# A change to a kernel

A Trainium2 kernel in Tile for eight cores. Each change is traced through the code before it is run; then its result is given, and at the end why.

## The inputs

From the reference program:

~~~python
D_MODEL = 1024
BATCH = 1
SEQ = 1024
DEPTH = 1
CHUNK = 64
N_META = 16
N_PAD = CHUNK - N_META
WINDOW = 128
WINDOW_CHUNKS = WINDOW // CHUNK
HEAD_DIM = 64
N_Q_HEADS = 8
N_KV_HEADS = 2
Q_PER_KV = N_Q_HEADS // N_KV_HEADS
ATTN_WIDTH = N_Q_HEADS * HEAD_DIM
KV_WIDTH = N_KV_HEADS * HEAD_DIM
POOL_WIDTH = D_MODEL // 2
POOL_WINDOWS = (2, 4, 8, 16)
N_POOL_GROUPS = len(POOL_WINDOWS)
POOL_GROUP = POOL_WIDTH // N_POOL_GROUPS
MAX_POOL = max(POOL_WINDOWS)
N_BRANCHES = 2
IN_WIDTH = ATTN_WIDTH + 2 * KV_WIDTH + POOL_WIDTH + N_BRANCHES * D_MODEL
REL_BUCKETS = 32
REL_MAX_DIST = 128
N_GROUPS = 4
EXPERTS_PER_GROUP = 4
N_EXPERTS = N_GROUPS * EXPERTS_PER_GROUP
TOP_K_INNER = 2
D_EXPERT = 256
EPS = 1e-6
NEG_INF = -1e30
kernel_name = "hybrid_swa_sink_pool_hmoe_block"
_drawn_inputs = setup_float32
def setup_float32(seed: int = 0) -> dict:
    key = jax.random.key(0)
    ks = jax.random.split(key, 21)
    nrm = lambda k, shape, s: jax.random.normal(k, shape, jnp.float32) * s
    return {
        "x": nrm(ks[0], (BATCH, SEQ, D_MODEL), 1.0),
        "meta_tokens": nrm(ks[1], (N_META, D_MODEL), 1.0),
        "rel_bias": nrm(ks[2], (REL_BUCKETS, N_Q_HEADS), 0.5),
        "attn_norm_g": 1.0 + nrm(ks[3], (DEPTH, D_MODEL), 0.05),
        "w_in": nrm(ks[4], (DEPTH, D_MODEL, IN_WIDTH), D_MODEL ** -0.5),
        "b_in": nrm(ks[5], (DEPTH, IN_WIDTH), 0.02),
        "sinks": nrm(ks[6], (DEPTH, N_Q_HEADS), 1.0),
        "pool_w": nrm(ks[7], (DEPTH, N_POOL_GROUPS, POOL_GROUP, POOL_GROUP), POOL_GROUP ** -0.5),
        "pool_scale": 1.0 + nrm(ks[8], (DEPTH, POOL_WIDTH), 0.1),
        "w_attn_out": nrm(ks[9], (DEPTH, ATTN_WIDTH, D_MODEL), ATTN_WIDTH ** -0.5),
        "w_pool_out": nrm(ks[10], (DEPTH, POOL_WIDTH, D_MODEL), POOL_WIDTH ** -0.5),
        "w_o": nrm(ks[11], (DEPTH, D_MODEL, D_MODEL), D_MODEL ** -0.5),
        "ffn_norm_g": 1.0 + nrm(ks[12], (DEPTH, D_MODEL), 0.05),
        "w_router_group": nrm(ks[13], (DEPTH, D_MODEL, N_GROUPS), D_MODEL ** -0.5),
        "b_router_group": nrm(ks[14], (DEPTH, N_GROUPS), 0.01),
        "w_router_expert": nrm(ks[15], (DEPTH, D_MODEL, N_EXPERTS), D_MODEL ** -0.5),
        "b_router_expert": nrm(ks[16], (DEPTH, N_GROUPS, EXPERTS_PER_GROUP), 0.01),
        "w_gate": nrm(ks[17], (DEPTH, N_EXPERTS, D_MODEL, D_EXPERT), D_MODEL ** -0.5),
        "w_up": nrm(ks[18], (DEPTH, N_EXPERTS, D_MODEL, D_EXPERT), D_MODEL ** -0.5),
        "w_down": nrm(ks[19], (DEPTH, N_EXPERTS, D_EXPERT, D_MODEL), D_EXPERT ** -0.5),
        "final_norm_g": 1.0 + nrm(ks[20], (D_MODEL,), 0.05),
    }
def setup_float32(seed=0):
    import zlib
    import numpy as np
    out = dict(_drawn_inputs(seed))
    spreads = {}
    factors = {'b_in': 2.845, 'sinks': 8.0, 'b_router_group': 5.399, 'b_router_expert': 6.189}
    for name, (base, spread) in spreads.items():
        noise = np.random.default_rng([zlib.crc32(name.encode()), seed]).standard_normal(out[name].shape)
        drawn = base * np.exp(spread * noise) if base else spread * noise
        out[name] = jnp.asarray(drawn.astype(out[name].dtype))
    for name, factor in factors.items():
        out[name] = (out[name] * factor).astype(out[name].dtype)
    return out
def setup_inputs():
    return {k: jnp.asarray(v).astype(jnp.bfloat16) for k, v in setup_float32(0).items()}
~~~

## The kernel

This version passes the check below.

~~~python
import numpy as np
import ml_dtypes
import concourse.bass as bass
from concourse import mybir
from concourse.libnrt import PhysicalAddress, get_dma_mask_from_physical, logical_to_physical_core_id
BF = mybir.dt.bfloat16
F32 = mybir.dt.float32
U32 = mybir.dt.uint32
ACT = mybir.ActivationFunctionType
ALU = mybir.AluOpType
AX = mybir.AxisListType
GROUPS = [list(range(8))]
CAP = 32
LIM = CAP
MORE = min(256 // (LIM + 1), 16)
NEG = -1.0e30
EPS = 1e-6
TINY = 2.0 ** -64
D = 1024
def input_shard_spec():
    return {}
def _bucket(rel):
    n = abs(rel)
    f = n if n < 8 else 7 + sum(n >= t for t in (8, 12, 16, 23, 32, 46, 64, 91))
    return f + (16 if rel > 0 else 0)
FW = 191 + 2 * 79
def _bias_onehots():
    tab = np.zeros((8, 32, FW), np.float32)
    for r in range(8):
        for m in range(191):
            tab[r, _bucket(m - 127), m] = 1.0
        for half in range(2):
            for m in range(79):
                tab[r, _bucket(m - 15 - 64 * (2 * r + 1 + half)), 191 + 79 * half + m] = 1.0
    return tab.astype(ml_dtypes.bfloat16)
def _consts():
    c = np.zeros((128, 457), np.float32)
    c[:, 440:456] = 4 + np.arange(16)[None, :] // 4
    c[:, 456] = 1.0
    c[:, 0:128] = np.eye(128)
    c[:, 128:256] = np.triu(np.ones((128, 128)), 1) - 64.0 * np.eye(128)
    c[:, 256:256 + CAP] = np.arange(CAP)[None, :] - 64.0
    c[:, 256 + LIM:256 + CAP] = 1000.0
    c[:, 288:304] = np.arange(16)[None, :]
    c[:, 304:312] = (np.arange(128)[:, None] // 16) == np.arange(8)[None, :]
    for p in range(128):
        c[p, 312 + (p // 64) * 64 + 63 - p % 64] = 1.0
    return c.astype(ml_dtypes.bfloat16)
def kernel(tc, ins, outs):
    nc = tc.nc
    out = outs[0]
    V, S, G, T = nc.vector, nc.scalar, nc.gpsimd, nc.tensor
    cst_d = nc.inline_tensor(_consts(), name="cst_tab")
    oh_d = nc.inline_tensor(_bias_onehots(), name="oh_tab")
    flag = np.zeros((8, 128, 2), np.float32)
    flag[0, :, 0] = 1.0
    flag[0, :, 1] = NEG
    flag_d = nc.inline_tensor(flag.astype(ml_dtypes.bfloat16), name="flag_tab")
    pid = nc.sync.partition_id()
    with tc.sbuf_pool(name="wp", bufs=1) as wp, tc.sbuf_pool(name="sb", bufs=1) as sb, \
            tc.tile_pool(name="dr", bufs=1, space=bass.MemoryType.DRAM) as dr, \
            tc.psum_pool(name="pp", bufs=8) as pp:
        p1_cm = tc.sbuf_pool(name="p1", bufs=1)
        p1 = p1_cm.__enter__()
        def ps(name):
            return pp.tile([128, 512], F32, name=name, tag="ps")
        def psb(name):
            return pp.tile([128, 1024], BF, name=name, tag="ps")
        def st(shape, dt, name, **kw):
            return sb.tile(shape, dt, name=name, **kw)
        def s1(shape, dt, name, **kw):
            return p1.tile(shape, dt, name=name, **kw)
        cst = st([128, 457], BF, "cst")
        ident = cst[:, 0:128]
        utri = cst[:, 128:256]
        iotac = cst[:, 256:288]
        iota16 = cst[:, 288:304]
        hmask = cst[:, 304:312]
        flip = cst[:, 312:440]
        igrp = cst[:, 440:456]
        onec = cst[:, 456:457]
        xa = st([128, D], BF, "xa")
        xb = st([80, D], BF, "xb", tag="xb")
        win_v = ins["w_in"][0].rearrange("(p k) n -> p k n", k=8)
        wqkv = wp.tile([128, 8, 768], BF, name="wqkv", tag="w_a")
        wpool = wp.tile([128, 8, 512], BF, name="wpool", tag="w_b")
        wg1 = p1.tile([128, 8, 1024], BF, name="wg1")
        wg2 = p1.tile([128, 8, 1024], BF, name="wg2")
        wao = p1.tile([128, 4, D], BF, name="wao")
        wpo = p1.tile([128, 4, D], BF, name="wpo")
        wo = wp.tile([128, 8, D], BF, name="wo")
        wde = wp.tile([128, 2, 2, D], BF, name="wde")
        oh = s1([32, FW], BF, "oh")
        relb = st([32, 8], BF, "relb")
        brow = s1([1, 3328], BF, "brow")
        rb = st([128, 20], BF, "rb")
        ag = st([128, 8], BF, "ag")
        fl = st([128, 2], BF, "fl")
        pw = s1([128, 4, 128], BF, "pw")
        x2 = ins["x"][0]
        prow = st([1, 2588], BF, "prow")
        wr = st([128, 8, 20], BF, "wr")
        wrg = s1([128, 8, 4], BF, "wrg")
        wre = s1([128, 8, 16], BF, "wre")
        xs = [st([128, 8, 4, CAP], BF, "xs%d" % q) for q in range(4)]
        xr = [st([128, 8, 4, CAP], BF, "xr%d" % q) for q in range(4)]
        yr = [[st([128, D], BF, "yr%d%d" % (j, t)) for t in range(2)] for j in range(2)]
        ys = [[st([128, D], BF, "ys%d%d" % (j, t)) for t in range(2)] for j in range(2)]
        every = [st([128, 7, 512], BF, "every%d" % n) for n in range(2)]
        S.dma_start(out=cst[:], in_=cst_d[:, :])
        S.dma_start(out=xb[0:16, :], in_=ins["meta_tokens"][:, :])
        S.dma_start(out=ag[:], in_=ins["attn_norm_g"][0].rearrange("(p k) -> p k", k=8))
        S.dma_start(out=brow[:], in_=ins["b_in"][:, :])
        S.dma_start(out=prow[:, 0:1024], in_=ins["ffn_norm_g"][:, :])
        nc.sync.dma_start(out=xa[:], in_=x2[bass.ds(pid * 128, 128), :])
        nc.sync.dma_start(out=xb[16:80, :], in_=x2[bass.ds(((pid + 7) % 8) * 128 + 64, 64), :])
        nc.sync.dma_start(out=wqkv[:, :, 512:768], in_=win_v[:, :, 512:768])
        nc.sync.dma_start(out=oh[:], in_=oh_d[bass.ds(pid, 1), :, :].rearrange("o b n -> (o b) n"))
        nc.sync.dma_start(out=relb[:], in_=ins["rel_bias"][:, :])
        nc.sync.dma_start(out=fl[:], in_=flag_d[bass.ds(pid, 1), :, :].rearrange("o b n -> (o b) n"))
        nc.sync.dma_start(out=wqkv[:, :, 0:512], in_=win_v[:, :, 0:512])
        E = mybir.EngineType
        order = tc.manual_schedule(engines={E.PE, E.Activation, E.DVE, E.Pool, E.SP})
        order.__enter__()
        zt = st([128, 512], BF, "zt")
        V.memset(zt[:], 0.0)
        ones = st([1, 208], BF, "ones")
        V.memset(ones[:], 1.0)
        mhalf = st([128, 1], F32, "mhalf")
        V.memset(mhalf[:], -0.5)
        for q in range(2):
            V.memset(every[q][:].rearrange("p r f -> p (r f)").bitcast(U32), 0)
        def warm(name, n):
            wu = ps(name)
            for i in range(n):
                T.matmul(wu[:], lhsT=zt[:, 0:128], rhs=zt[:], start=True, stop=True)
        warm("wu0", 9)
        cols = {}
        for nm, lo in (("vps", 640), ("kps", 512)):
            cols[nm] = ps(nm)
            T.matmul(cols[nm][:, 0:208], lhsT=brow[:, lo:lo + 128], rhs=ones[:], start=True, stop=False, skip_group_check=True)
        qps0 = ps("qps0")
        for i in range(2):
            T.matmul(qps0[:, 128 * i:128 * i + 128], lhsT=brow[:, 128 * i:128 * i + 128], rhs=ones[:, 0:128], start=True, stop=False,
                     skip_group_check=True)
        warm("wu00", 5)
        sq2 = st([128, D], BF, "sq2")
        hg = st([128, D], BF, "hg")
        sq, sqb = sq2, hg[0:80, :]
        uT = s1([128, 8, 208], BF, "uT")
        ssa = st([128, 1], F32, "ssa")
        ssb = st([80, 1], F32, "ssb")
        rna = st([128, 1], F32, "rna")
        rnb = st([80, 1], F32, "rnb")
        xna = s1([128, D], BF, "xna")
        xnb = s1([80, D], BF, "xnb")
        ag32 = st([128, 8], F32, "ag32")
        V.tensor_scalar(ag32[:], ag[:], 32.0, None, ALU.mult)
        S.activation(sq[:], xa[:], ACT.Square, accum_out=ssa[:])
        G.dma_start(out=prow[:, 1556:1564], in_=ins["sinks"][:, :])
        G.dma_start(out=prow[:, 1536:1540], in_=ins["b_router_group"][:, :])
        G.dma_start(out=prow[:, 1540:1556], in_=ins["b_router_expert"][:, :, :].rearrange("o g e -> o (g e)"))
        G.dma_start(out=prow[:, 1024:1536], in_=ins["pool_scale"][:, :])
        G.tensor_scalar(rna[:], ssa[:], EPS * D, None, ALU.add)
        G.tensor_tensor(rna[:], rna[:], mhalf[:], ALU.pow)
        V.tensor_scalar(xna[:], xa[:], rna[:], None, ALU.mult)
        S.activation(sqb, xb[:], ACT.Square, accum_out=ssb[:])
        G.tensor_scalar(rnb[:], ssb[:], EPS * D, None, ALU.add)
        G.tensor_tensor(rnb[:], rnb[:], mhalf[0:80, :], ALU.pow)
        G.dma_start(out=prow[:, 1564:2588], in_=ins["final_norm_g"][:].unsqueeze(0))
        flf = st([128, 2], F32, "flf")
        flm = st([128, 1], F32, "flm")
        G.tensor_copy(flf[:], fl[:])
        G.tensor_scalar(flm[:], fl[:, 0:1], -1.0, 1.0, ALU.mult, ALU.add)
        btab = s1([128, 8, 145], BF, "btab")
        fps = ps("fps")
        T.matmul(fps[0:8, 0:FW], lhsT=relb[:], rhs=oh[:], start=True, stop=True)
        fsb = s1([8, FW], BF, "fsb")
        S.copy(fsb[:], fps[0:8, 0:FW])
        fdr = dr.tile([8, FW], BF, name="fdr")
        nc.sync.dma_start(out=wpool[:], in_=win_v[:, :, 768:1280])
        nc.sync.dma_start(out=fdr[:], in_=fsb[:])
        nc.sync.dma_start(out=pw[:], in_=ins["pool_w"][0].rearrange("g c e -> c g e"))
        nc.sync.dma_start(out=wg1[:, :, 0:512], in_=win_v[:, :, 1280:1792])
        fa = fdr[:]
        for hf in range(2):
            rows = slice(64 * hf, 64 * hf + 64)
            nc.sync.dma_start(out=btab[rows, :, 0:16],
                              in_=bass.AP(fa.tensor, fa.offset + 191 + 79 * hf, [[1, 64], [FW, 8], [1, 16]]))
        nc.sync.dma_start(out=btab[0:64, :, 16:144], in_=bass.AP(fa.tensor, fa.offset, [[1, 64], [FW, 8], [1, 128]]))
        nc.sync.dma_start(out=wg1[:, :, 512:1024], in_=win_v[:, :, 1792:2304])
        nc.sync.dma_start(out=wao[:], in_=ins["w_attn_out"][0].rearrange("(t p) n -> p t n", p=128))
        nc.sync.dma_start(out=wg2[:, :, 0:512], in_=win_v[:, :, 2304:2816])
        nc.sync.dma_start(out=wpo[:], in_=ins["w_pool_out"][0].rearrange("(t p) n -> p t n", p=128))
        nc.sync.dma_start(out=wg2[:, :, 512:1024], in_=win_v[:, :, 2816:3328])
        wo_v = ins["w_o"][0].rearrange("(k p) n -> p k n", p=128)
        for k0, k1 in ((0, 4), (4, 6), (6, 8)):
            nc.sync.dma_start(out=wo[:, k0:k1], in_=wo_v[:, k0:k1])
        nc.sync.dma_start(out=wrg[:], in_=ins["w_router_group"][0].rearrange("(k p) n -> p k n", p=128))
        nc.sync.dma_start(out=wre[:], in_=ins["w_router_expert"][0].rearrange("(k p) n -> p k n", p=128))
        pt = {}
        def turn_x(nm, xn, n):
            pt[nm] = [psb("pt%s%d" % (nm, q)) for q in range(2)]
            xv = xn[:].rearrange("t (p k) -> t k p", k=8)
            for k in range(8):
                T.transpose(pt[nm][k // 4][:, k % 4 * n:(k % 4 + 1) * n], xv[:, k, :], ident[0:n, 0:n])
        def put_u(nm, n, lo, q):
            ks = slice(4 * q, 4 * q + 4)
            V.tensor_tensor(uT[:, ks, lo:lo + n], pt[nm][q][:, 0:4 * n].rearrange("p (k t) -> p k t", k=4),
                            ag32[:, ks].unsqueeze(2).to_broadcast([128, 4, n]), ALU.mult)
        fg = sb.tile([128, D], BF, name="fg")
        bpf = []
        def spread_fg(q):
            bpf.append(ps("bpf"))
            T.matmul(bpf[q][:], lhsT=ones[:, 0:128], rhs=prow[:, 512 * q:512 * q + 512], start=True, stop=True)
        turn_x("a", xna, 128)
        spread_fg(0)
        warm("wu1", 1)
        V.tensor_scalar(xnb[:], xb[:], rnb[:], None, ALU.mult)
        put_u("a", 128, 80, 0)
        for k in range(4, 8):
            S.mul(uT[:, k, 80:208], pt["a"][1][:, (k - 4) * 128:(k - 3) * 128], ag32[:, k:k + 1])
        turn_x("b", xnb, 80)
        spread_fg(1)
        warm("wu2", 2)
        put_u("b", 80, 0, 0)
        put_u("b", 80, 0, 1)
        for q in range(2):
            S.mul(fg[:, 512 * q:512 * q + 512], bpf[q][:], 32.0)
        hd = s1([128, 8, 16], BF, "hd")
        hd2 = s1([128, 8, 16], BF, "hd2")
        uTp = s1([128, 8, 16], BF, "uTp")
        G.tensor_scalar(hd[:], uT[:, :, 0:16], flf[:, 0:1], None, ALU.mult)
        G.tensor_scalar(hd2[:], uT[:, :, 64:80], flm[:], None, ALU.mult)
        G.tensor_tensor(uTp[:], hd[:], hd2[:], ALU.add)
        def spread(dst, src, n, mul):
            bp = ps("bp")
            T.matmul(bp[:, 0:n], lhsT=ones[:, 0:128], rhs=src, start=True, stop=True)
            S.mul(dst, bp[:, 0:n], mul)
        def column(name, lo):
            o = cols[name]
            for k in range(8):
                T.matmul(o[:, 0:208], lhsT=wqkv[:, k, lo:lo + 128], rhs=uT[:, k, :], start=False, stop=(k == 7), skip_group_check=True)
            return o
        vps = column("vps", 640)
        kps = column("kps", 512)
        vT = s1([128, 208], BF, "vT")
        vTm = s1([128, 8, 16], BF, "vTm")
        S.copy(vT[:], vps[:, 0:208])
        G.tensor_copy(vTm[:], vT[:, 0:16].unsqueeze(1).to_broadcast([128, 8, 16]))
        kT = s1([128, 208], BF, "kT")
        kTs = s1([128, 208], BF, "kTs")
        V.tensor_copy(kT[:], kps[:, 0:208])
        S.copy(kTs[0:64, :], kps[64:128, 0:208])
        S.copy(kTs[64:128, :], kps[0:64, 0:208])
        qT = s1([128, 4, 128], BF, "qT")
        for i in range(4):
            if i % 2 == 0:
                qps = ps("qps2") if i else qps0
            o = qps[:, i % 2 * 128:i % 2 * 128 + 128]
            for k in range(8):
                T.matmul(o, lhsT=wqkv[:, k, 128 * i:128 * i + 128], rhs=uT[:, k, 80:208], start=(i >= 2 and k == 0), stop=(i < 2 and k == 7),
                         skip_group_check=True)
            if i >= 2:
                T.matmul(o, lhsT=brow[:, 128 * i:128 * i + 128], rhs=ones[:, 0:128], start=False, stop=True, skip_group_check=True)
            if i % 2:
                S.mul(qT[:, i - 1:i + 1], qps[:, 0:256].rearrange("p (i t) -> p i t", i=2), 0.125)
        sps = ps("sps")
        T.matmul(sps[:, 0:28], lhsT=ones[:, 0:128], rhs=prow[:, 1536:1564], start=True, stop=True)
        for g in range(4):
            T.matmul(sps[:, 32 + g:33 + g], lhsT=prow[:, 1024 + 128 * g:1152 + 128 * g], rhs=ones[:, 0:1],
                     start=True, stop=True, skip_group_check=True)
        pscol = st([128, 4], F32, "pscol")
        V.tensor_copy(rb[:, 0:4], sps[:, 0:4])
        V.tensor_scalar(rb[:, 4:20], sps[:, 4:20], TINY, None, ALU.mult)
        V.tensor_scalar(pscol[:], sps[:, 32:36], 0.5, None, ALU.mult)
        V.tensor_copy(btab[:, :, 144:145], sps[:, 20:28].unsqueeze(2))
        vwp = psb("vwp")
        for c in range(2):
            T.transpose(vwp[:, 128 * c:128 * c + 128], vT[:, 16 + 64 * c:144 + 64 * c], ident)
        T.transpose(vwp[:, 256:384], vTm[:].rearrange("p a b -> p (a b)"), ident)
        vw = s1([128, 2, 128], BF, "vw")
        V.tensor_copy(vw[:], vwp[:, 0:256].rearrange("p (c n) -> p c n", c=2))
        vmb = s1([128, 8, 64], BF, "vmb")
        for g in range(2):
            V.tensor_tensor(vmb[:, 4 * g:4 * g + 4, :],
                            vwp[:, 256 + 64 * g:320 + 64 * g].unsqueeze(1).to_broadcast([128, 4, 64]),
                            hmask[:, 4 * g:4 * g + 4].unsqueeze(2).to_broadcast([128, 4, 64]), ALU.mult)
        dT = s1([128, 4, 128], BF, "dT")
        pooled = []
        def pool_in(g):
            pps = ps("pps%d" % g)
            for k in range(8):
                T.matmul(pps[:, 16:144], lhsT=wpool[:, k, 128 * g:128 * g + 128], rhs=uT[:, k, 80:208], start=(k == 0), stop=(k == 7),
                         skip_group_check=True)
            for k in range(8):
                T.matmul(pps[:, 0:16], lhsT=wpool[:, k, 128 * g:128 * g + 128], rhs=uTp[:, k, :], start=(k == 0), stop=(k == 7),
                         skip_group_check=True)
            p0 = s1([128, 144], F32, "pool%d_0" % g)
            (S.copy if g % 2 else V.tensor_copy)(p0[:], pps[:, 0:144])
            cur, sh = p0, 1
            while sh < 2 << g:
                nx = s1([128, 144], F32, "pool%d_%d" % (g, sh))
                lo = 2 * sh - 1
                G.tensor_tensor(nx[:, lo:144], cur[:, lo:144], cur[:, lo - sh:144 - sh], ALU.add)
                cur, sh = nx, sh * 2
            pooled.append((cur, p0))
        for g in range(4):
            pool_in(g)
        th = {}
        def gate(br, n):
            wg = (wg1, wg2)[br]
            gp = ps("gp%d%d" % (br, n))
            for k in range(8):
                T.matmul(gp[:], lhsT=uT[:, k, 80:208], rhs=wg[:, k, 512 * n:512 * n + 512], start=(k == 0), stop=False)
            lo = 1280 + 1024 * br + 512 * n
            T.matmul(gp[:], lhsT=ones[:, 0:128], rhs=brow[:, lo:lo + 512], start=False, stop=True)
            t_ = s1([128, 512], F32, "th%d%d" % (br, n), tag="th", bufs=3)
            S.activation(t_[:], gp[:], ACT.Tanh, scale=0.5)
            th[br, n] = t_
        S.copy(btab[64:128, :, 16:80], btab[0:64, :, 16:80])
        V.tensor_copy(btab[64:128, :, 80:144], btab[0:64, :, 80:144])
        V.tensor_scalar(btab[0:64, :, 16:80], btab[0:64, :, 16:80], flf[0:64, 1:2], None, ALU.add)
        gate(0, 0)
        pe = s1([128, 8, 145], BF, "pe")
        nmx = st([128, 8], F32, "nmx")
        ssum = st([128, 8], F32, "ssum")
        rs = st([128, 8], F32, "rs")
        pn = s1([128, 8, 128], BF, "pn")
        pm = s1([128, 8, 16], BF, "pm")
        rsv = rs[:].rearrange("p (g s) -> p g s", g=2)
        ssv = ssum[:].rearrange("p (g s) -> p g s", g=2)
        def normalise(g):
            gs = slice(4 * g, 4 * g + 4)
            V.reciprocal(rsv[:, g], ssv[:, g])
            V.tensor_tensor(pn[:, gs], pe[:, gs, 16:144], rs[:, gs].unsqueeze(2).to_broadcast([128, 4, 128]), ALU.mult)
            V.tensor_tensor(pm[:, gs], pe[:, gs, 0:16], rs[:, gs].unsqueeze(2).to_broadcast([128, 4, 16]), ALU.mult)
        for b in range(4):
            g, s = b // 2, b % 2
            h0 = 4 * g + s
            kk = kT if s == g else kTs
            rw = slice(64 * s, 64 * s + 64)
            sp = ps("sp%d" % b)
            T.matmul(sp[:, 0:290], lhsT=flip, rhs=btab[:, h0:h0 + 3:2, :], start=True, stop=False, skip_group_check=True)
            for hh in range(2):
                for c in range(2):
                    lq = qT[rw, 2 * g + hh, 64 * c:64 * c + 64]
                    rows = slice(64 * c, 64 * c + 64)
                    b0 = hh * 145
                    last = hh == 1 and c == 1
                    T.matmul(sp[rows, b0:b0 + 16], lhsT=lq, rhs=kk[rw, 0:16], start=False, stop=False, skip_group_check=True)
                    T.matmul(sp[rows, b0 + 16:b0 + 144], lhsT=lq, rhs=kk[rw, 16 + 64 * c:144 + 64 * c],
                             start=False, stop=last, skip_group_check=True)
            V.tensor_reduce(nmx[:, h0:h0 + 3:2], sp[:, 0:290].rearrange("p (h c) -> p h c", h=2), AX.X, ALU.max, negate=True)
            for hh in range(2):
                h = h0 + 2 * hh
                S.activation(pe[:, h, :], sp[:, hh * 145:(hh + 1) * 145], ACT.Exp, bias=nmx[:, h:h + 1], accum_out=ssum[:, h:h + 1])
        normalise(0)
        for g in range(2):
            cur, p0 = pooled[g]
            V.scalar_tensor_tensor(dT[:, g, :], cur[:, 16:144], 1.0 / (2 << g), p0[:, 16:144], ALU.mult, ALU.subtract)
        normalise(1)
        for g in range(2, 4):
            cur, p0 = pooled[g]
            V.scalar_tensor_tensor(dT[:, g, :], cur[:, 16:144], 1.0 / (2 << g), p0[:, 16:144], ALU.mult, ALU.subtract)
        gate(0, 1)
        ptb_ps = [psb("ptb0"), psb("ptb1")]
        ptm_ps = psb("ptm")
        ptm = s1([128, 128], BF, "ptm_s")
        ptb = s1([128, 8, 128], BF, "ptb_s")
        for h in range(8):
            T.transpose(ptb_ps[h // 4][:, h % 4 * 128:h % 4 * 128 + 128], pn[:, h, :], ident)
        T.transpose(ptm_ps[:, 0:128], pm[:].rearrange("p h j -> p (h j)"), ident)
        S.copy(ptb[:, 0:4], ptb_ps[0][:, 0:512].rearrange("p (h q) -> p h q", h=4))
        V.tensor_copy(ptb[:, 4:8], ptb_ps[1][:, 0:512].rearrange("p (h q) -> p h q", h=4))
        V.tensor_copy(ptm[:], ptm_ps[:, 0:128])
        yps = ps("yps")
        for g in range(4):
            T.matmul(yps[:, 128 * g:128 * g + 128], lhsT=pw[:, g, :], rhs=dT[:, g, :], start=True, stop=True)
        yT = s1([128, 4, 128], BF, "yT")
        V.tensor_tensor(yT[:], yps[:].rearrange("p (g t) -> p g t", g=4), pscol[:].unsqueeze(2).to_broadcast([128, 4, 128]), ALU.mult)
        aps = ps("aps")
        for h in range(8):
            t, s, g = h // 2, h % 2, h // 4
            for c in range(2):
                o = aps[64 * s:64 * s + 64, t * 128 + 64 * c:t * 128 + 64 * c + 64]
                T.matmul(o, lhsT=vw[:, c, 64 * g:64 * g + 64], rhs=ptb[:, h, 64 * c:64 * c + 64], start=True, stop=False, skip_group_check=True)
                T.matmul(o, lhsT=vmb[:, h, :], rhs=ptm[:, 64 * c:64 * c + 64], start=False, stop=True, skip_group_check=True)
        aT = s1([128, 4, 128], BF, "aT")
        S.mul(aT[:], aps[:].rearrange("p (t q) -> p t q", t=4), 0.5)
        mx = {}
        def proj(br, n):
            wz, act_in = ((wao, aT), (wpo, yT))[br]
            zp = ps("zp%d%d" % (br, n))
            for t in range(4):
                T.matmul(zp[:], lhsT=act_in[:, t, :], rhs=wz[:, t, 512 * n:512 * n + 512], start=(t == 0), stop=(t == 3))
            m_ = th[br, n]
            V.scalar_tensor_tensor(m_[:], m_[:], 1.0, zp[:], ALU.add, ALU.mult)
            mx[br, n] = m_
        mT = s1([128, 8, 128], BF, "mT")
        mb = s1([128, D], BF, "mb")
        def mix(n):
            sl = slice(512 * n, 512 * n + 512)
            V.tensor_tensor(mb[:, sl], mx[0, n][:], mx[1, n][:], ALU.add)
        def turn(n):
            m = psb("mtp%d" % n)
            for k in range(4):
                T.transpose(m[:, 128 * k:128 * k + 128], mb[:, 512 * n + 128 * k:512 * n + 128 * k + 128], ident)
            (V.tensor_copy if n else S.copy)(mT[:, 4 * n:4 * n + 4, :], m[:, 0:512].rearrange("p (k t) -> p k t", k=4))
        hps = [ps("hp0"), ps("hp1")]
        def resid(n, k0, k1):
            hp = hps[n]
            sl = slice(512 * n, 512 * n + 512)
            for k in range(k0, k1):
                T.matmul(hp[:], lhsT=mT[:, k, :], rhs=wo[:, k, sl], start=(k == 0), stop=(k == 7), skip_group_check=True)
        gate(1, 0)
        proj(0, 0)
        proj(0, 1)
        proj(1, 0)
        mix(0)
        gate(1, 1)
        turn(0)
        proj(1, 1)
        mix(1)
        resid(0, 0, 4)
        resid(1, 0, 4)
        turn(1)
        for n in range(2):
            T.matmul(hps[n][:], lhsT=ident, rhs=xa[:, 512 * n:512 * n + 512], start=False, stop=False, skip_group_check=True)
        wge = wp.tile([128, 2, 8, 256], BF, name="wge", tag="w_b")
        wue = wp.tile([128, 2, 8, 256], BF, name="wue", tag="w_a")
        for j in range(2):
            ex = bass.ds(pid * 2 + j, 1)
            nc.sync.dma_start(out=wge[:, j], in_=ins["w_gate"][0, ex].rearrange("o (k p) f -> p (o k) f", p=128))
            nc.sync.dma_start(out=wue[:, j], in_=ins["w_up"][0, ex].rearrange("o (k p) f -> p (o k) f", p=128))
            nc.sync.dma_start(out=wde[:, j], in_=ins["w_down"][0, ex].rearrange("o (t p) n -> p (o t) n", p=128))
        order.__exit__(None, None, None)
        order = tc.manual_schedule(engines={E.PE, E.Activation, E.DVE})
        order.__enter__()
        ss2 = st([128, 2], F32, "ss2")
        resid(0, 4, 6)
        resid(1, 4, 6)
        resid(0, 6, 8)
        resid(1, 6, 8)
        p1_cm.__exit__(None, None, None)
        p2_cm = tc.sbuf_pool(name="p2", bufs=1, reuse_waits="tile")
        p2 = p2_cm.__enter__()
        def st(shape, dt, name, **kw):
            return p2.tile(shape, dt, name=name, **kw)
        u2p = [psb("u2p0"), psb("u2p1")]
        u2T = st([128, 8, 128], BF, "u2T")
        def norm_in(n):
            sl = slice(512 * n, 512 * n + 512)
            V.tensor_tensor(hg[:, sl], hps[n][:], fg[:, sl], ALU.mult)
            for k in range(4):
                T.transpose(u2p[n][:, k * 128:(k + 1) * 128], hg[:, 512 * n + k * 128:512 * n + (k + 1) * 128], ident)
        def square(n):
            sl = slice(512 * n, 512 * n + 512)
            S.activation(sq2[:, sl], hps[n][:], ACT.Square, accum_out=ss2[:, n:n + 1])
        def u2turn(n, copy):
            copy(u2T[:, 4 * n:4 * n + 4], u2p[n][:, 0:512].rearrange("p (k t) -> p k t", k=4))
        norm_in(0)
        square(0)
        norm_in(1)
        square(1)
        u2turn(0, V.tensor_copy)
        G.tensor_copy(wr[:, :, 0:4], wrg[:])
        G.tensor_scalar(wr[:, :, 4:20], wre[:], TINY, None, ALU.mult)
        def rstd2(ss, name):
            r = st([128, 1], F32, name)
            V.scalar_tensor_tensor(r[:], ss[:, 0:1], EPS * D, ss[:, 1:2], ALU.add, ALU.add)
            G.tensor_tensor(r[:], r[:], mhalf[:], ALU.pow)
            return r
        r2 = rstd2(ss2, "r2")
        u2turn(1, V.tensor_copy)
        lp = ps("lp")
        for k in range(8):
            T.matmul(lp[:, 0:20], lhsT=u2T[:, k, :], rhs=wr[:, k, :], start=(k == 0), stop=(k == 7))
        warm("wu3", 8)
        lg = st([128, 24], F32, "lg")
        V.memset(lg[:, 0:4], -3.0e38)
        V.scalar_tensor_tensor(lg[:, 4:24], lp[:, 0:20], r2[:], rb[:], ALU.mult, ALU.add)
        u2 = st([128, D], BF, "u2")
        S.mul(u2[:], hg[:], r2[:])
        g8 = st([128, 8], F32, "g8")
        gi = st([128, 8], U32, "gi")
        V.max(out=g8[:], in_=lg[:, 0:8])
        V.max_index(out=gi[:], in_max=g8[:], in_values=lg[:, 0:8])
        le = st([128, 16], F32, "le")
        V.scalar_tensor_tensor(le[:], igrp, gi[:, 0:1], lg[:, 8:24], ALU.not_equal, ALU.subtract, reverse1=True)
        e8 = st([128, 8], F32, "e8")
        ei = st([128, 8], U32, "ei")
        V.max(out=e8[:], in_=le[:])
        V.max_index(out=ei[:], in_max=e8[:], in_values=le[:])
        m1 = st([128, 16], BF, "m1")
        m2 = st([128, 16], BF, "m2")
        V.tensor_scalar(m1[:], iota16, ei[:, 0:1], None, ALU.is_equal)
        V.tensor_scalar(m2[:], iota16, ei[:, 1:2], None, ALU.is_equal)
        pos = ps("pos")
        T.matmul(pos[:, 0:16], lhsT=utri, rhs=m1[:], start=True, stop=False)
        T.matmul(pos[:, 0:16], lhsT=utri, rhs=m2[:], start=False, stop=True)
        T.matmul(pos[0:1, 32:48], lhsT=onec, rhs=m1[:], start=True, stop=False, skip_group_check=True)
        T.matmul(pos[0:1, 32:48], lhsT=onec, rhs=m2[:], start=False, stop=True, skip_group_check=True)
        dm = st([128, 2, 8, CAP], BF, "dm")
        posv = pos[:, 0:16].rearrange("p (s j) -> p j s", j=2)
        warm("wu4", 2)
        ngm = st([128, 1], F32, "ngm")
        G.tensor_scalar(ngm[:], g8[:, 0:1], -1.0, None, ALU.mult)
        dd = st([128, 1], F32, "dd")
        G.tensor_tensor(dd[:], e8[:, 1:2], e8[:, 0:1], ALU.subtract)
        for j in range(2):
            V.tensor_tensor(dm[:, j], iotac.unsqueeze(1).to_broadcast([128, 8, CAP]),
                            posv[:, j].unsqueeze(2).to_broadcast([128, 8, CAP]), ALU.is_equal)
        most = st([1, 1], U32, "most")
        V.tensor_reduce(most[:], pos[0:1, 32:48], AX.X, ALU.max)
        for j in range(2):
            for kk in range(4):
                dp = ps("dp%d%d" % (j, kk))
                for q in range(2):
                    k = 2 * kk + q
                    T.matmul(dp[:, 256 * q:256 * q + 256], lhsT=u2[:, 128 * k:128 * k + 128], rhs=dm[:, j], start=True, stop=True)
                b = 2 * j + kk // 2
                dst = xs[b][:, :, kk % 2 * 2:kk % 2 * 2 + 2, :].rearrange("p s q c -> p q s c")
                src = dp[:].rearrange("p (q s c) -> p q s c", q=2, s=8)
                if kk % 2:
                    S.copy(dst, src)
                    with tc.collective(replica_groups=GROUPS, shared_outs=[xr[b][:]], sems=1, stream="d%d" % b) as cc:
                        inc = cc.remote_dma_broadcast_einops(
                            xr[b][:].rearrange("p r k c -> p r (k c)"), xs[b][:].rearrange("p s k c -> p s (k c)"),
                            remote_sem=cc.sems[0], rearrange="R p S f -> S p R f")
                        cc.wait_inc(cc.sems[0], inc, acquire=[xr[b][:]])
                else:
                    V.tensor_copy(dst, src)
        gex = st([128, 4], F32, "gex")
        gsum = st([128, 1], F32, "gsum")
        S.activation(gex[:], lg[:, 4:8], ACT.Exp, bias=ngm[:], accum_out=gsum[:])
        ed = st([128, 1], F32, "ed")
        S.activation(ed[:], dd[:], ACT.Exp, scale=1.0 / TINY)
        den = st([128, 1], F32, "den")
        V.scalar_tensor_tensor(den[:], ed[:], 1.0, gsum[:], ALU.add, ALU.mult)
        w1 = st([128, 1], F32, "w1")
        V.reciprocal(w1[:], den[:])
        V.tensor_scalar(w1[:], w1[:], 0.5, None, ALU.mult)
        w2 = st([128, 1], F32, "w2")
        V.tensor_tensor(w2[:], w1[:], ed[:], ALU.mult)
        gt = st([128, 16], F32, "gt")
        V.tensor_scalar(gt[:], m1[:], w1[:], None, ALU.mult)
        V.scalar_tensor_tensor(gt[:], m2[:], w2[:], gt[:], ALU.mult, ALU.add)
        dgo = st([128, 2, 2, 8, 16], BF, "dgo")
        gtv = gt[:].rearrange("p (s j) -> p j s", j=2)
        for j in range(2):
            V.tensor_tensor(dgo[:, j].rearrange("p t s c -> p s t c"), dm[:, j].rearrange("p s (t c) -> p s t c", t=2),
                            gtv[:, j].unsqueeze(2).unsqueeze(3).to_broadcast([128, 8, 2, 16]), ALU.mult)
        ng = sb.tile([128, D], BF, name="ng", tag="xb")
        for q in range(2):
            spread(ng[:, 512 * q:512 * q + 512], prow[:, 1564 + 512 * q:2076 + 512 * q], 512, 32.0)
        hT = [st([128, 2, 2, 8, 16], BF, "hT%d" % j) for j in range(2)]
        yps = {}
        def mm_in(o, j, f, q, ks):
            w = (wge, wue)[q]
            for k in ks:
                T.matmul(o, lhsT=w[:, j, k, 128 * f:128 * f + 128], rhs=xr[2 * j + k // 4][:, :, k % 4, :],
                         start=(k == 0), stop=(k == 7))
        def silu(j, f, gp, up, ts):
            tt = st([128, 8, 2, 16], F32, "tt%d%d" % (j, f))
            aa = st([128, 8, 2, 16], F32, "aa%d%d" % (j, f))
            gv = gp.rearrange("p (r t c) -> p r t c", r=8, t=2)
            uv = up.rearrange("p (r t c) -> p r t c", r=8, t=2)
            S.activation(tt[:], gv, ACT.Tanh, scale=0.5)
            hv = hT[j][:, f].rearrange("p t r c -> p r t c")
            for t in ts:
                V.scalar_tensor_tensor(aa[:, :, t], tt[:, :, t], 1.0, gv[:, :, t], ALU.add, ALU.mult)
            for t in ts:
                V.tensor_tensor(hv[:, :, t], aa[:, :, t], uv[:, :, t], ALU.mult)
        def expert_in(j, f, ts=(slice(0, 2),)):
            gu = ps("gu%d%d" % (j, f))
            for q in range(2):
                mm_in(gu[:, 256 * q:256 * q + 256], j, f, q, range(8))
            silu(j, f, gu[:, 0:256], gu[:, 256:512], ts)
        def expert_in_halves(j):
            gu = {(f, q): ps("gu%d%d%d" % (j, f, q)) for f in range(2) for q in range(2)}
            for f in range(2):
                for q in range(2):
                    mm_in(gu[f, q][:, 0:256], j, f, q, range(4))
            for f in range(2):
                for q in range(2):
                    mm_in(gu[f, q][:, 0:256], j, f, q, range(4, 8))
                silu(j, f, gu[f, 0][:, 0:256], gu[f, 1][:, 0:256], (slice(0, 2),))
        def expert_out(j, f):
            for t in range(2):
                for n in range(2):
                    if f == 0:
                        yps[j, t, n] = ps("yp%d%d%d" % (j, t, n))
                    T.matmul(yps[j, t, n][:], lhsT=hT[j][:, f, t].rearrange("p r c -> p (r c)"),
                             rhs=wde[:, j, f, 512 * n:512 * n + 512], start=(f == 0), stop=(f == 1))
        def give_back(j):
            for t in range(2):
                V.tensor_copy(ys[j][t][:, 0:512], yps[j, t, 0][:])
                S.copy(ys[j][t][:, 512:1024], yps[j, t, 1][:])
                with tc.collective(replica_groups=GROUPS, shared_outs=[yr[j][t][:]], sems=1, stream="c%d%d" % (j, t)) as cc:
                    inc = cc.remote_dma_broadcast_einops(yr[j][t][:], ys[j][t][:], remote_sem=cc.sems[0],
                                                         rearrange="R (S c) f -> S (R c) f")
                    cc.wait_inc(cc.sems[0], inc, acquire=[yr[j][t][:]])
        def combine(j, t, n):
            T.matmul(hps[n][:], lhsT=dgT[:, 2 * j + t, :], rhs=yr[j][t][:, 512 * n:512 * n + 512],
                     start=False, stop=(j == 1 and t == 1), skip_group_check=True)
        expert_in_halves(0)
        expert_out(0, 0)
        expert_in(1, 0)
        expert_out(0, 1)
        give_back(0)
        expert_in(1, 1, (slice(0, 1), slice(1, 2)))
        expert_out(1, 0)
        dgp = psb("dgp")
        for q in range(4):
            T.transpose(dgp[:, q * 128:(q + 1) * 128], dgo[:, q // 2, q % 2].rearrange("p s c -> p (s c)"), ident)
        dgT = st([128, 4, 128], BF, "dgT")
        S.copy(dgT[:], dgp[:, 0:512].rearrange("p (q t) -> p q t", q=4))
        expert_out(1, 1)
        give_back(1)
        for t in range(2):
            for n in range(2):
                combine(0, t, n)
        full = nc.values_load(most[0:1, 0:1], engines=(E.PE, E.Activation, E.DVE, E.SP), min_val=0, max_val=128)
        with tc.If(full > LIM):
            x2t = st([128, 8, 128], BF, "x2t")
            for n in range(2):
                xp = psb("xp%d" % n)
                for k in range(4):
                    T.transpose(xp[:, 128 * k:128 * k + 128], u2[:, 512 * n + 128 * k:512 * n + 128 * k + 128], ident)
                V.tensor_copy(x2t[:, 4 * n:4 * n + 4], xp[:, 0:512].rearrange("p (k t) -> p k t", k=4))
            pos2 = ps("pos2")
            T.matmul(pos2[:, 0:16], lhsT=utri, rhs=m1[:], start=True, stop=False)
            T.matmul(pos2[:, 0:16], lhsT=utri, rhs=m2[:], start=False, stop=True)
            T.matmul(pos2[0:1, 32:48], lhsT=onec, rhs=m1[:], start=True, stop=False, skip_group_check=True)
            T.matmul(pos2[0:1, 32:48], lhsT=onec, rhs=m2[:], start=False, stop=True, skip_group_check=True)
            gov = st([128, 16], F32, "gov")
            V.scalar_tensor_tensor(gov[:], pos2[:, 0:16], LIM - 64.0, gt[:], ALU.is_ge, ALU.mult)
            cu = st([1, 16], F32, "cu")
            c8 = st([1, 8], F32, "c8")
            ci = st([1, 8], U32, "ci")
            V.scalar_tensor_tensor(cu[:], iota16[0:1], 1.0 / 32, pos2[0:1, 32:48], ALU.mult, ALU.add)
            V.max(out=c8[:], in_=cu[:])
            V.max_index(out=ci[:], in_max=c8[:], in_values=cu[:])
            for e0 in range(0, MORE, 8):
                if e0:
                    V.match_replace(out=cu[:], in_to_replace=c8[:], in_values=cu[:], imm_value=-1.0)
                    V.max(out=c8[:], in_=cu[:])
                    V.max_index(out=ci[:], in_max=c8[:], in_values=cu[:])
                cib = st([1, 8], BF, "cib%d" % e0)
                V.tensor_copy(cib[:], ci[:])
                T.matmul(pos2[:, 64:72], lhsT=ones[:, 0:128], rhs=cib[:], start=True, stop=True, skip_group_check=True)
                cis = st([128, 8], F32, "cis%d" % e0)
                V.tensor_copy(cis[:], pos2[:, 64:72])
                for i in range(min(8, MORE - e0)):
                    sel = nc.values_load(ci[0:1, i:i + 1], engines=(E.SP,), min_val=0, max_val=15)
                    wgo = st([128, 8, 512], BF, "wgo", tag="wgo")
                    wdo = st([128, 2, D], BF, "wdo", tag="wdo")
                    for q, w in enumerate(("w_gate", "w_up")):
                        nc.sync.dma_start(out=wgo[:, :, 256 * q:256 * q + 256],
                                          in_=ins[w][0, bass.ds(sel, 1)].rearrange("o (k p) f -> p (o k) f", p=128))
                    nc.sync.dma_start(out=wdo[:], in_=ins["w_down"][0, bass.ds(sel, 1)].rearrange("o (t p) n -> p (o t) n", p=128))
                    go = ps("go")
                    for k in range(8):
                        T.matmul(go[:], lhsT=x2t[:, k], rhs=wgo[:, k], start=(k == 0), stop=(k == 7))
                    gsel = st([128, 16], F32, "gsel", tag="gsel")
                    gcol = st([128, 1], F32, "gcol", tag="gcol")
                    V.scalar_tensor_tensor(gsel[:], iota16, cis[:, i:i + 1], gov[:], ALU.is_equal, ALU.mult, accum_out=gcol[:])
                    tto = st([128, 256], F32, "tto", tag="tto")
                    hto = st([128, 256], BF, "hto", tag="hto")
                    S.activation(tto[:], go[:, 0:256], ACT.Tanh, scale=0.5)
                    V.scalar_tensor_tensor(tto[:], tto[:], 1.0, go[:, 0:256], ALU.add, ALU.mult)
                    V.scalar_tensor_tensor(hto[:], tto[:], gcol[:], go[:, 256:512], ALU.mult, ALU.mult)
                    hp = psb("hp")
                    for f in range(2):
                        T.transpose(hp[:, 128 * f:128 * f + 128], hto[:, 128 * f:128 * f + 128], ident)
                    htt = st([128, 2, 128], BF, "htt", tag="htt")
                    V.tensor_copy(htt[:], hp[:, 0:256].rearrange("p (f t) -> p f t", f=2))
                    for n in range(2):
                        for f in range(2):
                            T.matmul(hps[n][:], lhsT=htt[:, f], rhs=wdo[:, f, 512 * n:512 * n + 512], start=False, stop=False,
                                     skip_group_check=True)
        hn = st([128, 512], BF, "hn")
        ss3 = st([128, 2], F32, "ss3")
        for t in range(2):
            for n in range(2):
                combine(1, t, n)
        bs = st([128, 6], F32, "bs")
        bm = st([128, 2], F32, "bm")
        V.bn_stats(bs[:], hps[0][:])
        S.activation(sq2[:, 512:1024], hps[1][:], ACT.Square, accum_out=ss3[:, 0:1])
        V.scalar_tensor_tensor(bm[:], bs[:, 1:5:3], 256.0, bs[:, 1:5:3], ALU.mult, ALU.mult)
        V.scalar_tensor_tensor(bm[:], bm[:], 1.0, bs[:, 2:6:3], ALU.mult, ALU.add, accum_out=ss3[:, 1:2])
        r3 = rstd2(ss3, "r3")
        V.tensor_tensor(hn[:], hps[0][:], ng[:, 0:512], ALU.mult)
        fo = [st([128, 512], BF, "fo%d" % n) for n in range(2)]
        V.tensor_scalar(fo[0][:], hn[:], r3[:], None, ALU.mult)
        V.scalar_tensor_tensor(fo[1][:], hps[1][:], r3[:], ng[:, 512:1024], ALU.mult, ALU.mult)
        piece = [(q // 2, slice(64 * (q % 2), 64 * (q % 2) + 64)) for q in range(4)]
        with tc.collective(replica_groups=GROUPS, shared_outs=[e[:] for e in every], sems=4, stream="o") as cc:
            for arm in tc.SwitchCoreId([mybir.EngineType.Pool]):
                me = arm.logical % 8
                root = logical_to_physical_core_id(arm.logical - me, arm.node_id_4, trn_type="TRN2")
                if me:
                    pa = PhysicalAddress.from_phys(root)
                    for q, (n, rows) in enumerate(piece):
                        cc.remote_dma(every[n][rows, me - 1, :], fo[n][rows, :], remote_sem=cc.sems[q], pid=pa.pnc, routing_id=pa.rid,
                                      dma_engine_mask=get_dma_mask_from_physical(int(arm) % 128, root))
                else:
                    total = 0
                    for r in range(1, 8):
                        src = logical_to_physical_core_id(arm.logical + r, arm.node_id_4, trn_type="TRN2")
                        total += bin(get_dma_mask_from_physical(src, root)).count("1")
                    cc.wait_entry_barrier(synchronizes=[e[:] for e in every])
                    for q, (n, rows) in enumerate(piece):
                        cc.wait_inc(cc.sems[q], total, acquire=[every[n][rows]])
        order.__exit__(None, None, None)
        ov = out[0].rearrange("(r p) f -> p r f", p=128)
        for n in range(2):
            nc.sync.dma_start(out=ov[:, 0, 512 * n:512 * n + 512], in_=fo[n][:])
        for n, rows in piece:
            nc.sync.dma_start(out=ov[rows, 1:8, 512 * n:512 * n + 512], in_=every[n][rows])
        p2_cm.__exit__(None, None, None)
~~~

## The check

Each version is built for the chip and then run in the instruction-level simulator with its race detector on. The run must end, and the outputs must be finite and agree with the reference within bounds. A version can fail by a data race, a semaphore race, a deadlock, NaN or inf, wrong values, a read of memory that it has not written, or a refusal by the build. The simulator fills memory that was never written with NaN and refuses most reads of bytes that still belong to an earlier tile. Tile gives a tile its slot at its first write; tiles of one tag take their slots in the order in which the code first writes them, while other ready work may be reordered; a deadlock over slots is found when the kernel is built. The race detector takes semaphore waits and drains, with what follows from them, as order. Queue order serves between TensorE's matmuls and transposes, except in the row-tile case below; on another engine it does not order a compute instruction's write after an earlier compute instruction's read, whatever the distance. It also counts as data races, when nothing orders them, two engines on one PSUM bank and 32-partition quadrant, reads included; two matmuls from different row tiles of one tiling mode into one bank and quadrant; and two Pool instructions in which different Q7 cores both read or both write the same 16 partitions, the cores being counted from each operand's start partition. A wait on an engine's compute instruction covers its earlier compute instructions. Most reads of SBUF or PSUM bytes last written under another tensor's name are refused, padding included.

## Change 1, to the kernel above

~~~diff
--- before.py
+++ after.py
@@ -110,8 +110,6 @@
         S.dma_start(out=cst[:], in_=cst_d[:, :])
         S.dma_start(out=xb[0:16, :], in_=ins["meta_tokens"][:, :])
         S.dma_start(out=ag[:], in_=ins["attn_norm_g"][0].rearrange("(p k) -> p k", k=8))
-        S.dma_start(out=brow[:], in_=ins["b_in"][:, :])
-        S.dma_start(out=prow[:, 0:1024], in_=ins["ffn_norm_g"][:, :])
         nc.sync.dma_start(out=xa[:], in_=x2[bass.ds(pid * 128, 128), :])
         nc.sync.dma_start(out=xb[16:80, :], in_=x2[bass.ds(((pid + 7) % 8) * 128 + 64, 64), :])
         nc.sync.dma_start(out=wqkv[:, :, 512:768], in_=win_v[:, :, 512:768])
@@ -157,16 +155,18 @@
         ag32 = st([128, 8], F32, "ag32")
         V.tensor_scalar(ag32[:], ag[:], 32.0, None, ALU.mult)
         S.activation(sq[:], xa[:], ACT.Square, accum_out=ssa[:])
-        G.dma_start(out=prow[:, 1556:1564], in_=ins["sinks"][:, :])
-        G.dma_start(out=prow[:, 1536:1540], in_=ins["b_router_group"][:, :])
-        G.dma_start(out=prow[:, 1540:1556], in_=ins["b_router_expert"][:, :, :].rearrange("o g e -> o (g e)"))
-        G.dma_start(out=prow[:, 1024:1536], in_=ins["pool_scale"][:, :])
+        G.dma_start(out=brow[:], in_=ins["b_in"][:, :])
+        G.dma_start(out=prow[:, 0:1024], in_=ins["ffn_norm_g"][:, :])
         G.tensor_scalar(rna[:], ssa[:], EPS * D, None, ALU.add)
         G.tensor_tensor(rna[:], rna[:], mhalf[:], ALU.pow)
         V.tensor_scalar(xna[:], xa[:], rna[:], None, ALU.mult)
         S.activation(sqb, xb[:], ACT.Square, accum_out=ssb[:])
         G.tensor_scalar(rnb[:], ssb[:], EPS * D, None, ALU.add)
         G.tensor_tensor(rnb[:], rnb[:], mhalf[0:80, :], ALU.pow)
+        G.dma_start(out=prow[:, 1556:1564], in_=ins["sinks"][:, :])
+        G.dma_start(out=prow[:, 1536:1540], in_=ins["b_router_group"][:, :])
+        G.dma_start(out=prow[:, 1540:1556], in_=ins["b_router_expert"][:, :, :].rearrange("o g e -> o (g e)"))
+        G.dma_start(out=prow[:, 1024:1536], in_=ins["pool_scale"][:, :])
         G.dma_start(out=prow[:, 1564:2588], in_=ins["final_norm_g"][:].unsqueeze(0))
         flf = st([128, 2], F32, "flf")
         flm = st([128, 1], F32, "flm")
~~~

### Trace

1. Hunk by hunk.
 - Hunk 1 removes two ScalarE-queue loads from the preamble: `brow[:]` from `b_in` (a `[1, 3328]` BF tile in pool `p1`), and `prow[:, 0:1024]` from `ffn_norm_g` (part of the `[1, 2588]` BF tile `prow` in `sb`).
 - Hunk 2a adds the same two loads as `G.dma_start`, inside the manual schedule, after `S.activation(sq[:], xa[:], ACT.Square, accum_out=ssa[:])`.
 - Hunk 2b moves the four small `prow` loads (columns 1556:1564, 1536:1540, 1540:1556 and 1024:1536) from before the `rna` pair to after the `rnb` pair, still on GpSimd.
 - No shape, tag, PSUM bank or explicit semaphore changes.

2. Legality of the moved loads. Each is plain BF to BF with one partition and one contiguous row: 6656 bytes for `brow`, 2048 bytes for `prow`. The Trainium skill's DMA page allows plain copies from the GpSimd queue; only the plain DMA transpose is tied to SP and ACT. No PSUM is touched. This point closes on the operands.

3. `prow[:, 0:1024]`: who reads it, and when? The first reader is `spread_fg(0)`, with `rhs=prow[:, 512 * q:512 * q + 512]`, q = 0, columns 0 to 511. It is called after `turn_x("a", xna, 128)`. `spread_fg(1)` reads 512 to 1023 later still. In text order the new load stands well before both, so Tile records a read after a write and makes the matmul wait on the DMA's completion. Closed by the position of `spread_fg(0)` after `G.dma_start(out=prow[:, 0:1024], ...)`.

4. The four small `prow` loads. Their readers are the `sps` matmuls, `rhs=prow[:, 1536:1564]` and `lhsT=prow[:, 1024 + 128 * g:1152 + 128 * g]`. For g = 0 that is 1024:1152 and for g = 3 it is 1408:1536. These stand after `column(...)` and the `qT` loop, far below the loads. The columns 1536:1540, 1540:1556 and 1556:1564 tile 1536:1564 exactly. `final_norm_g` fills 1564:2588, which `spread` into `ng` reads later. All of these close by coverage and position.

5. Could the four loads behind the `rnb` pair form a cycle on GpSimd? The `rna` pair waits for `ssa`, from ScalarE's Square of `xa`; the `rnb` pair waits for `ssb`. Those Squares need only `xa` and `xb`, loaded in the preamble. Neither needs a `prow` column. No cycle here.

6. `brow`: who reads it first? The block after `warm("wu0", 9)` runs `for nm, lo in (("vps", 640), ("kps", 512))`.
 - First trip: `T.matmul(cols[nm][:, 0:208], lhsT=brow[:, lo:lo + 128], rhs=ones[:], start=True, ...)` reads `brow[:, 640:768]`.
 - Second trip: it reads `brow[:, 512:640]`.
 - Then `qps0` reads `brow[:, 0:128]` for i = 0 and `brow[:, 128:256]` for i = 1.

 All four stand above `warm("wu00", 5)`, which is above the `sq2` allocation and hence above the new `G.dma_start(out=brow[:], in_=ins["b_in"][:, :])`.

7. Does any other line write `brow` before those matmuls? The tile is made by `brow = s1([1, 3328], BF, "brow")`, which writes nothing. The only writer in the old code was the removed ScalarE load, and the only writer now is the GpSimd load. So four matmuls are traced with an operand that has no write ahead of it.

8. Could scheduling put the DMA ahead of the matmuls anyway? Dependencies come from the access history in traced order, so the matmul has no earlier write to wait for. The DMA instead becomes a write after a read and must wait for the matmuls. The block also lies inside `tc.manual_schedule` with `E.PE` and `E.Pool` among its engines. Tile gives the slot at the first write, so at the first matmul `brow` has no slot or, at best, bytes that nobody has filled. A deadlock would need the matmul to wait for the DMA, and no such edge follows from the history. The finding stands: a read of memory never written.

9. Later `brow` reads, for i = 2 and 3 of `qT` and in `gate` (columns from 1280 up to 3328), stand after the load and are sound. The `cols` and `qps0` bias terms would feed K, V and two Q tiles with unwritten, NaN-filled data if the read were let through, so NaN would be the secondary sign.

10. Weighing. The `prow` moves hold. The `brow` move carries its sole write below four of its reads, on every schedule. The first fault met is the `vps` matmul reading `brow[:, 640:768]`, forecast as a read of never-written memory. A builder refusal for a slotless tile is the nearest alternative, and NaN comes after that.

Verdict before the run: it reads memory that it has not written, or goes out of bounds (chance of passing: 2 in 100).

### Result

The version read memory that it had not written, or went out of bounds.

~~~text
concourse.bass_interp.WorkerFailure: Worker process crashed during simulation: 2 (exit code 1), 3 (exit code 1), 4 (exit code 1), 5 (exit code 1), 6 (exit code 1), 7 (exit code 1), 8 (exit code 1)
Worker 2 raised RuntimeError: Attempt to read data for sbuf tensor brow_123 (id: 19) accessed memory that's uninitialized
(The other workers' errors are in this exception's `raised`, and on stderr.)
~~~

## Trying a fix

Steps 6 to 8 found this fault: the message's `brow_123` is the tile `brow`, read by four bias matmuls above its only load. Worker 2's error is the one printed. The repair puts that load, still on the GpSimd queue, above `warm("wu0", 9)`.

~~~diff
--- before.py
+++ after.py
@@ -133,4 +133,5 @@
             for i in range(n):
                 T.matmul(wu[:], lhsT=zt[:, 0:128], rhs=zt[:], start=True, stop=True)
+        G.dma_start(out=brow[:], in_=ins["b_in"][:, :])
         warm("wu0", 9)
         cols = {}
@@ -156,5 +157,4 @@
         V.tensor_scalar(ag32[:], ag[:], 32.0, None, ALU.mult)
         S.activation(sq[:], xa[:], ACT.Square, accum_out=ssa[:])
-        G.dma_start(out=brow[:], in_=ins["b_in"][:, :])
         G.dma_start(out=prow[:, 0:1024], in_=ins["ffn_norm_g"][:, :])
         G.tensor_scalar(rna[:], ssa[:], EPS * D, None, ALU.add)
~~~

The one load of `brow` now precedes every read in traced order, so the `vps`, `kps` and `qps0` matmuls wait for its completion. It has no earlier access to wait for, and no Pool instruction ahead of it in the manual schedule can block it. Space and tile shapes stay as they were. The small risk left is a fault in the moved `prow` loads that the first error hid, but each of them precedes its readers. Chance of passing: 95 in 100.

The patched version passed the check.

The run confirms that the patched version builds and passes, `prow` moves included; it was not run on a chip. The patch cures the fault and adds only the order that the four matmuls need. The `brow` load stays on the GpSimd queue, so what is given up is only its place below the Square of `xa`. A place between `warm("wu0", 9)` and the `cols` loop would also serve by the code. No run tested either hunk alone.

## Why change 1 failed

Tile takes dependencies from the access history, so a write must stand in program order above a read that is to wait for it; the check refuses most reads of unwritten bytes. Before the change the preamble load on the ScalarE queue stood above all four matmuls and protected them.

A chip would be harmed too (not run): nothing orders the load before those matmuls, so K, V and half of Q would take their bias from whatever SBUF held.

The trace in hindsight. The forecast was right. Steps 6 and 7, which hold, decided it. Step 8 left open whether `brow` "has no slot or, at best, bytes that nobody has filled", and step 10 kept a builder refusal as the nearest alternative; the result settles both, since the build went through and the simulator refused the read. The step 10 ranking of NaN as later is also settled: the run stopped at the read.

To carry over. When a load is moved down under Tile, list every reader of the bytes that it writes, early bias or warm-up matmuls included, and check that the load still stands above the first of them, since a later write gives the earlier read nothing to wait for.
